# A change to a kernel

A Trainium2 kernel in raw Bass. Each change is traced through the code before it is run; then its result is given, and at the end why.

## The inputs

From the reference program:

~~~python
D_MODEL = 1024
BATCH = 1
SEQ = 1024
DEPTH = 1
GRID_W = 64
CTX_LEN = 256
EPS = 1e-6
CONV_CH = 256
CONV_WIDTH = 31
GDN_HEADS = 4
GDN_DK = 64
GDN_DV = 64
GDN_WIDTH = GDN_HEADS * GDN_DV
GDN_QKV = 2 * GDN_HEADS * GDN_DK + GDN_WIDTH
SHORT_CONV = 5
GDN_CHUNK = 64
HEAD_DIM = 64
ATTN_Q_HEADS = 8
ATTN_KV_HEADS = 2
ATTN_GROUP = ATTN_Q_HEADS // ATTN_KV_HEADS
ATTN_WIDTH = ATTN_Q_HEADS * HEAD_DIM
Q_BLOCK = 128
ROPE_THETA = 10000.0
MIX_WIDTH = CONV_CH + GDN_WIDTH + ATTN_WIDTH
N_GROUPS = 4
EXPERTS_PER_GROUP = 8
N_EXPERTS = N_GROUPS * EXPERTS_PER_GROUP
TOP_K = 2
D_EXPERT = 512
MOE_BLOCK = 128
IN_SIZES = (GDN_QKV, 2 * GDN_HEADS, 2 * GDN_HEADS,
            ATTN_KV_HEADS * HEAD_DIM, ATTN_KV_HEADS * HEAD_DIM,
            CONV_CH, CONV_CH, GDN_WIDTH, ATTN_WIDTH)
CTX_STATE_COLS = GDN_QKV + 4 * GDN_HEADS + 2 * ATTN_KV_HEADS * HEAD_DIM
D_IN = CTX_STATE_COLS + 2 * CONV_CH + GDN_WIDTH + ATTN_WIDTH
kernel_name = "hybrid_conv_deltanet_gqa_hmoe_dit"
~~~

The reference program's inputs, by name, type and shape:

~~~text
x: float32 [1, 1024, 1024]
c: float32 [1, 1024]
ctx: float32 [1, 256, 1024]
c_ctx: float32 [1024]
mod_w: float32 [1, 1024, 6144]
mod_b: float32 [1, 6144]
norm1_g: float32 [1, 1024]
norm2_g: float32 [1, 1024]
w_in: float32 [1, 1024, 2320]
conv_dw_w: float32 [1, 31, 256]
conv_dw_b: float32 [1, 256]
conv_ln_g: float32 [1, 256]
conv_ln_b: float32 [1, 256]
conv_pw_w: float32 [1, 256, 256]
conv_pw_b: float32 [1, 256]
gdn_conv_w: float32 [1, 5, 768]
gdn_a_log: float32 [1, 2, 4]
gdn_dt_bias: float32 [1, 2, 4]
gdn_norm_g: float32 [1, 64]
attn_q_norm_g: float32 [1, 64]
attn_k_norm_g: float32 [1, 64]
w_out: float32 [1, 1024, 1024]
router_group_w: float32 [1, 1024, 4]
router_group_b: float32 [1, 4]
router_expert_w: float32 [1, 1024, 32]
router_expert_b: float32 [1, 32]
expert_w_gate: float32 [1, 32, 1024, 512]
expert_w_up: float32 [1, 32, 1024, 512]
expert_w_down: float32 [1, 32, 512, 1024]
final_norm_g: float32 [1024]
~~~

## The kernel

This version passes the check below. Parts that the changes do not touch are left out, as marked.

~~~python
from contextlib import ExitStack
import concourse.bass as bass
from concourse import mybir
F32 = mybir.dt.float32
F32R = mybir.dt.float32r
I32 = mybir.dt.int32
U32 = mybir.dt.uint32
ALU = mybir.AluOpType
ACT = mybir.ActivationFunctionType
AX = mybir.AxisListType
P = 128
D = 1024
KT = D // P
L, LC = 1024, 256
NT, NCT = L // P, LC // P
TA = NT + NCT
TOK = L + LC
# ... lines 18 to 42 left out
def constants():
# ... lines 44 to 46 left out
    earlier = p < f
# ... lines 48 to 51 left out
    places = [np.repeat(np.resize(np.asarray(v), P)[:, None], P, axis=1) for v in rank_tables()]
    cst = np.concatenate([np.asarray(m, np.float32) for m in wide_masks + narrow + places], axis=1)
    row = np.repeat(np.arange(L // 64), 64).astype(np.float32)
    col = (np.arange(L) % 64).astype(np.float32)
    inv = (10000.0 ** (-np.arange(16, dtype=np.float32) / 16)).astype(np.float32)
    ang = np.stack([row[:, None] * inv, col[:, None] * inv], axis=1)
    cos = np.cos(ang).astype(np.float32)
    sin = np.sin(ang).astype(np.float32)
    ctab = np.stack([cos, cos], axis=2).reshape(L, 64)
    stab = np.stack([-sin, sin], axis=2).reshape(L, 64)
    rope = np.concatenate([ctab, stab], axis=1).astype(np.float32)
# ... lines 63 to 66 left out
def trunk(nc, x, c, ctx_in, c_ctx, mod_w, mod_b, norm1_g, norm2_g, w_in,
# ... lines 68 to 72 left out
    with ctx:
        live = []
        def sem(name):
            live.append(nc.alloc_semaphore(name))
            return live[-1]
# ... lines 78 to 85 left out
        psum = ctx.enter_context(nc.psum_tensor("psum", [P, 8, 512], F32))
        def at(kb, *dims, dt=F32):
            n = 1
            for d in dims:
                n *= d
            o = int(kb * 256)
            v = arena[:, o:o + n] if o < CUT else small[:, o - CUT:o - CUT + n]
            if dt != F32:
                v = v.bitcast(dt)
            if len(dims) == 2:
                v = v.rearrange("p (a b) -> p a b", a=dims[0])
            elif len(dims) == 3:
                v = v.rearrange("p (a b c) -> p a b c", a=dims[0], b=dims[1])
            elif len(dims) == 4:
                v = v.rearrange("p (a b c d) -> p a b c d", a=dims[0], b=dims[1], c=dims[2])
            return v
# ... lines 102 to 122 left out
        cvg = at(186.25, 2, L + CW - 1)
# ... lines 124 to 135 left out
        ropet, cacc, kn = at(149, NT, P), at(131, 2, L), at(51, TA, KVH, HD)
# ... lines 137 to 145 left out
        NX = 19 + NE + 5
        xn_dram = nc.dram_tensor("normed_rows", (L, D), F32).ap()
        y_dram = nc.dram_tensor("expert_out", (NX * P, D), F32).ap()
        gate_dram = nc.dram_tensor("gate_rows", (2, D), F32).ap()
        s_small, s_id = sem("s_small"), sem("s_id")
        s_x = [sem(f"s_x{i}") for i in range(TA)]
        s_w12, s_w12b, s_wkv, s_w3, s_modb = sem("s_w12"), sem("s_w12b"), sem("s_wkv"), sem("s_w3"), sem("s_modb")
        s_ring = [sem(f"s_ring{i}") for i in range(3)]
        s_pads, s_cs = sem("s_pads"), sem("s_cs")
        s_slice, s_modrow, s_cols, s_colv = sem("s_slice"), sem("s_modrow"), sem("s_cols"), sem("s_colv")
        s_gates = sem("s_gates")
        s_modA, s_modD, s_modC, s_row2 = sem("s_modA"), sem("s_modD"), sem("s_modC"), sem("s_row2")
        s_ssq, s_std, s_rstd, s_xn = sem("s_ssq"), sem("s_std"), sem("s_rstd"), sem("s_xn")
        s_pj, s_pja, s_pjd = sem("s_pj"), sem("s_pja"), sem("s_pjd")
        s_tap, s_tapt, s_tapv, s_col, s_gain, s_rope = (sem("s_" + n) for n in ("tap", "tapt", "tapv", "col", "gain", "rope"))
        s_pad2, s_sc, s_silu, s_conv = (sem("s_" + n) for n in ("pad2", "sc", "silu", "conv"))
        s_kv, s_ssk, s_stdk, s_kn = (sem("s_" + n) for n in ("kv", "ssk", "stdk", "kn"))
        s_sqp, s_ssq2, s_std2, s_rec, s_vq, s_pq = (sem("s_" + n) for n in ("sqp", "ssq2", "std2", "rec", "vq", "pq"))
        s_ones, s_mean, s_xc, s_sqc, s_var, s_lstd, s_lrec, s_ln, s_hc = (
            sem("s_" + n) for n in ("ones", "mean", "xc", "sqc", "var", "lstd", "lrec", "ln", "hc"))
        qn = qtok.rearrange("p t (h d) -> p t h d", d=HD)
        idr = at_r("ident_r", 88, P)
        attnT, convT = at(17, 4, L), at(33, 2, L)
# ... lines 169 to 179 left out
        s2_kt, s2_ktv, s2_ktl, s2_zo, s2_zk, s2_zero, s2_idr = (
            sem("s2_" + n) for n in ("kt", "ktv", "ktl", "zo", "zk", "zero", "idr"))
        s2_t, s2_qt, s2_a, s2_nm, s2_row, s2_rowv = (sem("s2_" + n) for n in ("t", "qt", "a", "nm", "row", "rowv"))
        s2_hi, s2_qs, s2_hi2, s2_qs2 = sem("s2_hi"), sem("s2_qs"), sem("s2_hi2"), sem("s2_qs2")
        s2_zrow, s2_fill, s2_pw = sem("s2_zrow"), sem("s2_fill"), sem("s2_pw")
        s2_st, s2_exp, s2_pv, s2_first, s2_add, s2_den, s2_rec, s2_o = (
            sem("s2_" + n) for n in ("st", "exp", "pv", "first", "add", "den", "rec", "o"))
        s2_part = sem("s2_part")
        s2_pwm, s2_out, s2_ev = sem("s2_pwm"), sem("s2_out"), sem("s2_ev")
# ... lines 189 to 220 left out
        def evac_jobs(eng, me, n0, n1):
            for n in range(n0, n1):
# ... lines 223 to 228 left out
                if kind == "xT":
                    a0, na = GROUPS[i]
                    dst, src = hT[:, j, a0 * P:(a0 + na) * P], b[:, 0:na * P]
                    if e == "A":
                        nc.scalar.activation(dst, src, ACT.Copy).then_inc(done, 1)
# ... lines 234 to 250 left out
                elif kind == "kv":
                    nc.scalar.activation(ab[:, i, :], b[:, 0:16], ACT.Copy)
# ... lines 253 to 261 left out
                if e == "A":
                    nc.scalar.activation(dst, src, ACT.Copy).then_inc(done, 1)
# ... lines 264 to 296 left out
        def conformer_step():
# ... lines 298 to 303 left out
            if j == 0:
                nc.vector.wait_ge(s_pjd, evacuated(27 + 4 * m, "D"))
                ins = nc.vector.tensor_scalar(cacc[:, m, :], cvg[:, m, 0:L], dwT[:, m, 0:1], ccol[:, 0, m:m + 1],
                                              ALU.mult, ALU.add)
            else:
                ins = nc.vector.scalar_tensor_tensor(cacc[:, m, :], cvg[:, m, j:j + L], dwT[:, m, j:j + 1],
# ... lines 310 to 333 left out
        def queries(act, n):
# ... lines 335 to 337 left out
            nc.scalar.activation(qT2[n % 4], psum[:, MISC, :], ACT.Copy).then_inc(s2_qt, 1)
# ... lines 339 to 363 left out
        def row_out(act, n):
# ... lines 365 to 367 left out
            nc.scalar.activation(qTm[n % 4], psum[:, MISC, :], ACT.Copy).then_inc(s2_rowv, 1)
# ... lines 369 to 422 left out
        def _(pool):
# ... lines 424 to 434 left out
            for v in (cvg[:, :, 0:15], cvg[:, :, 15 + L:30 + L]):
# ... lines 436 to 471 left out
        def _(act):
# ... lines 473 to 494 left out
            for j in range(2, 4):
                last = nc.scalar.activation(modrow[0:2, j * 512:(j + 1) * 512], psum[32 * j:32 * j + 2, 0, :], ACT.Copy)
# ... lines 497 to 509 left out
            nc.scalar.activation(idr, ident, ACT.Copy).then_inc(s2_idr, 1)
            act.wait_ge(s_ssk, 1)
            nc.scalar.activation(ssh[:, 64:84], ssh[:, 64:84], ACT.Sqrt, bias=eps_h[:, 0:1], scale=1.0 / HD).then_inc(s_stdk, 1)
            def keys_out(g0):
                for g in range(g0, g0 + 3):
# ... lines 515 to 517 left out
                    nc.scalar.activation(kTh[:, v, o:o + w], psum[:, g % 3, 0:w], ACT.Copy).then_inc(s2_ktv, 1)
# ... lines 519 to 837 left out
        def _(sp):
            sp.dma_start(wpw, conv_pw_w.rearrange("a (k p) n -> p (a k) n", p=P)).then_inc(s2_pw, 16)
            sp.wait_ge(s2_zrow, 1)
            sp.dma_start(y_dram.rearrange("(p b) (a n) -> p (b a) n", p=P, n=256),
                         zrow.unsqueeze(1).broadcast_to([P, NX * D // 256, 256])).then_inc(s2_fill, 16)
# ... lines 843 to 903 left out
        def _(act):
# ... lines 905 to 915 left out
            def raw_out(p):
                hh, m = divmod(p, QH // 2)
                act.wait_ge(s2_pv, KTL * (p + 1))
                nc.scalar.activation(attnT[:, m, hh * 512:(hh + 1) * 512], psum[:, 7, :], ACT.Copy).then_inc(s2_ev, 1)
# ... lines 920 to 1068 left out
        gdnT = at(57, 2, L)
# ... lines 1070 to 1081 left out
        early_dram = nc.dram_tensor("early_out", (2, L, 512), F32).ap()
# ... lines 1083 to 1089 left out
        def sems(names):
            return (sem("s3_" + n) for n in names.split())
# ... lines 1092 to 1097 left out
        s3_dlow, s3_dinc, s3_G, s3_Q, s3_L, s3_PT = sems("dlow dinc G Q L PT")
        s3_low = [sem("s3_low0"), sem("s3_low1")]
        s3_sys, s3_base, s3_back, s3_inv = ([sem(f"s3_{n}{g}") for g in range(2)] for n in ("sys", "base", "back", "inv"))
# ... lines 1101 to 1103 left out
        s3_esp, s3_est = ([sem(f"s3_{n}{i}") for i in range(2)] for n in ("esp", "est"))
# ... lines 1105 to 1129 left out
        def inverse_in(eng, g, n):
            s0, ns = SLOTS[g]
            v = (XT_all, X_all)[n]
            for m in range(8):
                rows = bass.AP(inv_h, ((n * 8 + m) * TA + 2 * s0) * 8 * 256, [[16, 16], [256, 16 * ns], [1, 16]])
# ... lines 1135 to 1138 left out
        def _(sp):
# ... lines 1140 to 1147 left out
            def collect(t):
                g = group(t)
                sp.wait_ge(s3_low[t % 2], 16 * (t // 2 + 1))
                for n in range(8):
                    q0 = t % 2 * 64 + n * 8
                    diagonal = bass.AP(low_h, t * P * 512 + n * 16 * 512 + n % 4 * 16, [[64, 8], [512, 16], [1, 16]])
# ... lines 1154 to 1276 left out
        def _(act):
            link = [0]
            def chain(ins):
                link[0] += 1
                bump(act, s3_a, ins, link[0])
            def tokens(t):
                act.wait_ge(s3_tr, 2 * t + 1)
                nc.scalar.activation(tok[:, t, 0:2].rearrange("p a h d -> p (a h d)"), psum[:, 2 * t % 4, :], ACT.Copy
# ... lines 1285 to 1300 left out
            nc.scalar.activation(v[:, :, 0], v[:, :, 0], ACT.Sqrt, bias=e2[:, 1:2], scale=float(HD))
            nc.scalar.activation(v[:, :, 1], v[:, :, 1], ACT.Sqrt, bias=e2[:, 0:1], scale=1.0).then_inc(s3_stdn, 1)
            def transposed(t):
# ... lines 1304 to 1309 left out
                nc.scalar.activation(kqT[:, t % 2, 0:na], psum[:, 0, 0:na * P].rearrange("p (a n) -> p a n", a=na), ACT.Copy)
                nc.scalar.activation(kbT[:, t % 2], psum[:, 1, :].rearrange("p (a n) -> p a n", a=4), ACT.Copy
# ... lines 1312 to 1317 left out
            def early_sums(e):
# ... lines 1319 to 1322 left out
                nc.scalar.activation(early_y(e), psum[:, EARLY_BANK[e], :], ACT.Copy).then_inc(s3_ey, 1)
# ... lines 1324 to 1336 left out
            for t in range(1, TA):
# ... lines 1338 to 1341 left out
                if t <= 5:
                    zeros = ident[:, 0:HD].unsqueeze(1).unsqueeze(1).broadcast_to([P, 2, 8, HD])
                    nc.scalar.activation(XT_all[:, 2 * t - 2:2 * t], zeros, ACT.Copy, scale=0.0).then_inc(s3_clear, 1)
# ... lines 1345 to 1363 left out
            def merged(t, level):
                act.wait_ge(s3_WT, 2 * t + 1 + level)
                for c_ in range(2):
                    last = nc.scalar.activation(WT_[half(c_), t % 2], bank(4 * (t % 2) + c_)[half(c_)], ACT.Copy)
                last.then_inc(s3_WTv, 1)
            def corner(t):
                act.wait_ge(s3_R32, t + 1)
                for c_ in range(2):
                    r = slice(64 * c_ + 32, 64 * c_ + 64)
                    last = nc.scalar.activation(X_all[r, t, 4:8, 0:32], bank(4 * (t % 2) + 2 + c_)[r, 4:8, 0:32], ACT.Copy)
                last.then_inc(s3_T1, 1)
            def outputs(t):
# ... lines 1376 to 1379 left out
                for c_ in range(2):
                    last = nc.scalar.activation(wT_all[:, t, :, half(c_)], bank(b0 + c_)[:, 0:4], ACT.Copy)
                last.then_inc(s3_wv, 1)
                if lat(t):
                    act.wait_ge(s3_u, t + 1)
                    for i in range(2):
                        last = nc.scalar.activation(qgT_all[:, t - NCT, 2 * i:2 * i + 2],
                                                    psum[:, b0 + i, 256:512].rearrange("p (h n) -> p h n", h=2), ACT.Copy)
# ... lines 1388 to 1398 left out
            def chain(ins):
                link[0] += 1
                bump(dve, s3_v, ins, link[0])
# ... lines 1402 to 1535 left out
        def _(pe):
# ... lines 1537 to 1653 left out
            def blocks(b, t, lhs, rhs, which=range(8)):
                for a in which:
# ... lines 1656 to 1744 left out
        xn = [at(4 * t if t < 4 else 25 + 4 * t, D) for t in range(NT)]
        fourth = ExitStack()
        b4 = fourth.enter_context(nc.Block())
        def sems4(names):
            return (sem("s4_" + n) for n in names.split())
# ... lines 1750 to 1753 left out
        s4_ssq, s4_rms, s4_rrms, s4_xn, s4_early0, s4_early1 = sems4("ssq rms rrms xn early0 early1")
# ... lines 1755 to 1793 left out
        def _(act):
            for i in range(4, STEPS):
                for d in range(2):
# ... lines 1797 to 1802 left out
                    nc.scalar.activation(o1s[r, i % 2].rearrange("p h n -> p (h n)"), psum[r, 4 + d, 0:256], ACT.Copy
# ... lines 1804 to 1806 left out
            for n in range(4):
                m, hh = divmod(n, 2)
                act.wait_ge(s4_yt, n + 1)
                nc.scalar.activation(gdnT[:, m, hh * 512:(hh + 1) * 512], psum[:, n, :], ACT.Copy).then_inc(s4_yv, 1)
# ... lines 1811 to 1820 left out
        def _(dve):
            link = [0]
            def chain(ins):
                link[0] += 1
                bump(dve, s4_v, ins, link[0])
# ... lines 1826 to 1871 left out
            def normalise(t):
# ... lines 1873 to 1877 left out
                nc.vector.tensor_scalar(xn[t], x1[:, t], rstd[:, t:t + 1], None, ALU.mult).then_inc(s4_xn, 1)
# ... lines 1879 to 1956 left out
            for n in range(4):
                m, hh = divmod(n, 2)
                for t in range(4):
                    last = nc.tensor.transpose(psum[:, n, t * P:(t + 1) * P],
                                               otok[:, hh * 4 + t, 2 * m:2 * m + 2].rearrange("p h n -> p (h n)"), ident)
                last.then_inc(s4_yt, 1)
            pe.wait_ge(s4_yv, 4)
            for n in range(2 * NT):
                if n >= 4:
                    pe.wait_ge(s4_ev, n - 3)
                    sums(n)
                project(n, late_k).then_inc(s4_mm, 1)
        fourth.close()
        retire_semaphores()
        STEPS6 = [BLOCKS6[b] for b in ORDER6]
        NS = len(STEPS6)
        LOOP_ROW = LOOP_BLOCK * P
        assert sorted(ORDER6) + [LOOP_BLOCK] == list(range(len(BLOCKS6)))
        owner6, final6 = {}, {}
        for s in range(NS):
            for h, (_, _, r) in enumerate(STEPS6[s]):
                owner6.setdefault(r, (s, h))
                final6[r] = s
        loop_rank = BLOCKS6[LOOP_BLOCK][0][2]
        def first_row(s):
            return ORDER6[s] * P
        h2T = at(101, 2, KT, 512)
        wr = at(97, KT, NG + NE)
        lgT = at(98.5, 2, 512)
        lg = at(162, NT, NG + NE)
        gpad, gmax = at(164, NT, 8), at(164.25, NT, 8)
        gidx, gidf = at(164.5, NT, 8, dt=U32), at(164.75, NT, 1)
        gexp, gsum = at(165, NT, NG), at(165.25, NT)
        inG, le = at(166, NT, NE), at(167, NT, NE)
        m1, i1 = at(168, NT, 8), at(168.25, NT, 8, dt=U32)
        m2, i2 = at(168.5, NT, 8), at(168.75, NT, 8, dt=U32)
        sel1, sel2, selS = at(169, NT, NE), at(170, NT, NE), at(171, NT, NE)
        before = at(172, NE, NT + 1)
        chosen, go_on = at(57, NE, NT + 1), at(58.5, NE, NT + 1)
        pos, late = at(174, NT, NE), at(175, NT, NE)
        more = at(176, NE, 8)
        cnt, key, over, nbs, bend, bst, zer = (at(177 + .125 * i, NE) for i in range(7))
        base_cap, diff, ranked = at(178, 2, NE), at(178.25, NE), at(178.375, NE)
        base, cap = base_cap[:, 0], base_cap[:, 1]
        gt, gt2, onehot = (at(179 + .125 * i, NE) for i in range(3))
        keyc, rkc, exf = at(179.5, 1), at(179.53125, 1), at(179.625, NE + 1)
        ended = at(57, NE, NE)
        blkf = at(184, NE)
        slf1, slf2 = at(184.75, NT), at(184.875, NT)
        e_row, g_row, j_row, b_row = at(186, NE), at(186.25, NE), at(186.5, 8), at(186.75, NE)
        rev_row, rev_col, e_col = at(187, NE), at(187.25, 1), at(187.3125, 1)
        rbias = at(188, NG + NE)
        early, ones5 = at(190, P), at(190.5, P)
        places = at(180, 2, P)
        i1f, i2f, e2, wsum = at(191.5, NT, 1), at(191.625, NT, 1), at(191.75, NT), at(191.875, NT)
        w1, w2 = at(202.5, NT), at(202.625, NT)
        slot1, slot2 = at(202.75, NT, dt=I32), at(202.875, NT, dt=I32)
        exs, loop_e, loop_n = at(203, NE, dt=I32), at(203.25, NE + 1, dt=I32), at(203.5, 1, dt=I32)
        NB = NX
        table, loop_rows, loop_mark = at(193, NB, dt=I32), at(193.5, 1, dt=I32), at(193.75, NE + 3)
        loop_zero = at(193.53125, 1, dt=I32)
        loop_y = at(193.5625, NE + 1, dt=I32)
        row_hot, blk, above = at(32, 2, NT, P), at(41, 2, NT, 2, NB), at(60.75, 2, NT, NB + 1)
        blk_id, blk_w = blk[:, :, :, 0], blk[:, :, :, 1]
        NL = NB - LOOP_ROW // P
# ... lines 2022 to 2027 stand in the diff
            return (sem("s5_" + n) for n in names.split())
        s5_wr, s5_early, s5_iota, s5_rows, s5_ex, s5_loop = sems5("wr early iota rows ex loop")
        s5_v, s5_t, s5_ta, s5_td = sems5("v t ta td")
# ... lines 2031 to 2044 stand in the diff
        done6 = {"G": s6_G, "U": s6_U, "D": s6_D}
        from6 = {"G": gw, "U": uw, "D": dw}
        order6 = []
        for s in range(NS + 1):
            for kind, u in (("G", s), ("U", s), ("D", s - 1)):
                if 0 <= u < NS:
                    order6 += [(kind, r) for h, (_, _, r) in enumerate(STEPS6[u]) if owner6[r] == (u, h)]
        order6.pop()
        def released(piece):
            kind, r = piece
            return 3 * final6[r] + {"G": 0, "U": 1, "D": 5}[kind]
        place6, held = {}, [None] * NR
        for piece in order6:
            slot = held.index(None) if None in held else min(range(NR), key=lambda i: released(held[i]))
            before_ = held[slot]
            place6[piece] = slot, (place6[before_][1] if before_ else 0) + 1, before_
            held[slot] = piece
        last_rank, next_rank = STEPS6[NS - 1][0][2], STEPS6[NS - 2][0][2]
        LOOP_SLOT = {kind: place6[kind, r][:2] for kind, r in (("G", last_rank), ("U", last_rank), ("D", next_rank))}
        assert all(held[slot] == (kind, last_rank if kind != "D" else next_rank) for kind, (slot, _) in LOOP_SLOT.items())
        final_slot = min((i for i in range(NR) if i not in [slot for slot, _ in LOOP_SLOT.values()]),
                         key=lambda i: released(held[i]))
        LAST_SLOT = final_slot, place6[held[final_slot]][1] + 1, held[final_slot]
        def expert_in(sp, kind, r):
            slot, n, before_ = place6[kind, r]
            ex = sp.value_load(exs[0:1, r:r + 1], min_val=0, max_val=NE - 1)
            if before_:
                sp.wait_ge(done6[before_[0]], final6[before_[1]] + 1)
            sp.dma_start(ring6[slot], from6[kind][:, bass.ds(ex, 1)].rearrange("p e f -> p (e f)")).then_inc(s6_w[slot], 16)
        EARLY6 = 5
        @b5.sync
        def _(sp):
            sp.dma_start(wr[:, :, 0:NG], router_group_w.rearrange("a (p k) n -> p (a k) n", p=P)).then_inc(s5_wr, 16)
            sp.dma_start(wr[:, :, NG:], router_expert_w.rearrange("a (p k) n -> p (a k) n", p=P)).then_inc(s5_wr, 16)
            sp.dma_start(rbias[:, 0:NG], drow(router_group_b)).then_inc(s5_wr, 16)
            sp.dma_start(rbias[:, NG:], drow(router_expert_b)).then_inc(s5_wr, 16)
            sp.dma_start(early, cst[:, M_EARLY * P:(M_EARLY + 1) * P]).then_inc(s5_early, 16)
            sp.dma_start(places, cst[:, M_PLACES:M_PLACES + 2 * P].rearrange("p (a n) -> p a n", a=2)).then_inc(s5_early, 16)
            for t in range(NT):
                sp.dma_start(xn_dram[t * P:(t + 1) * P, :], xn[t]).then_inc(s5_xn, 16)
            sp.wait_ge(s5_ex, 1)
            sp.wait_ge(s5_l, 2)
            for kind, r in order6[:EARLY6]:
                expert_in(sp, kind, r)
        @b5.gpsimd
        def _(pool):
            e = nc.gpsimd
            e.memset(zer, 0.0)
            e.memset(chosen[:, :, 0:1], 0.0)
            e.memset(go_on[:, :, 0:1], 0.0)
            e.memset(go_on[:, :, 1:], 1.0)
            e.memset(ones5, 1.0)
            e.memset(loop_zero, 0)
            e.memset(gpad, NEG)
            f = dict(allow_small_or_imprecise_dtypes=True)
            e.iota(e_row, [[1, NE]], base=0, channel_multiplier=0, **f)
            e.iota(g_row, [[1, NG], [0, EPG]], base=0, channel_multiplier=0, **f)
            e.iota(j_row, [[P, 8]], base=0, channel_multiplier=0, **f)
            e.iota(b_row, [[1, NE]], base=0, channel_multiplier=0, **f)
            e.iota(rev_row, [[-1, NE]], base=NE - 1, channel_multiplier=0, **f)
            e.iota(rev_col, [[0, 1]], base=NE - 1, channel_multiplier=-1, **f)
            e.iota(blk_edge, [[P, NB + 1]], base=0, channel_multiplier=0, **f)
            e.iota(lane_row, [[1, P]], base=0, channel_multiplier=0, **f)
            e.iota(tok_col, [[P, NT]], base=0, channel_multiplier=1, **f)
            e.iota(e_col, [[0, 1]], base=0, channel_multiplier=1, **f).then_inc(s5_iota, 1)
            e.iota(loop_y, [[1, NE + 1]], base=LOOP_ROW // P - 1, channel_multiplier=0, **f).then_inc(s5_iota, 1)
            pool.wait_ge(s5_iota, 2)
            e.iota(loop_y[:, 0:1], [[0, 1]], base=first_row(NS - 1) // P, channel_multiplier=0, **f).then_inc(s5_iota, 1)
        @b5.scalar
        def _(act):
            for n in range(2 * KT):
                hh, k = divmod(n, KT)
                if k % 2 == 0:
                    act.wait_ge(s5_t, n + 1)
                    nc.scalar.activation(h2T[:, hh, k], psum[:, n % 4, :], ACT.Identity, bias=colB2[:, k:k + 1],
                                         scale=colA2[:, k:k + 1]).then_inc(s5_ta, 1)
            act.wait_ge(s5_lt, 1)
            nc.scalar.activation(lgT[0:NG + NE, 0], psum[0:NG + NE, 4, :], ACT.Copy).then_inc(s5_lta, 1)
            act.wait_ge(s5_le, 1)
            nc.scalar.activation(gexp, gexp, ACT.Exp).then_inc(s5_exp, 1)
# ... lines 2125 to 2132 stand in the diff
        @b5.vector
        def _(dve):
            e = nc.vector
            link = [0]
            def chain(ins):
                link[0] += 1
                bump(dve, s5_v, ins, link[0])
            for n in range(2 * KT):
                hh, k = divmod(n, KT)
                if k % 2:
                    dve.wait_ge(s5_t, n + 1)
                    e.tensor_scalar(h2T[:, hh, k], psum[:, n % 4, :], colA2[:, k:k + 1], colB2[:, k:k + 1],
                                    ALU.mult, ALU.add).then_inc(s5_td, 1)
            ne = NG + NE
            dve.wait_ge(s5_lt, 1)
            e.tensor_copy(lgT[64:64 + ne, 1], psum[64:64 + ne, 5, :]).then_inc(s5_ltd, 1)
            dve.wait_ge(s5_wr, 64)
            dve.wait_ge(s5_iota, 1)
            for hh in range(2):
                dve.wait_ge(s5_l, hh + 1)
                last = e.tensor_tensor(lg[:, 4 * hh:4 * hh + 4], psum[:, 6 - 3 * hh, 0:4 * ne].rearrange("p (t n) -> p t n", t=4),
                                       rbias.unsqueeze(1).broadcast_to([P, 4, ne]), ALU.add)
            chain(last)
            chain(e.tensor_copy(gpad[:, :, 0:NG], lg[:, :, 0:NG]))
            for t in range(NT):
                last = e.max(gmax[:, t], gpad[:, t])
            chain(last)
            for t in range(NT):
                last = e.max_index(gidx[:, t], gmax[:, t], gpad[:, t])
            last.then_inc(s5_ord, 1)
            e.tensor_tensor(gexp, lg[:, :, 0:NG], gmax[:, :, 0:1].broadcast_to([P, NT, NG]), ALU.subtract
                            ).then_inc(s5_le, 1)
            dve.wait_ge(s5_ord, 1)
            chain(e.tensor_copy(gidf, gidx[:, :, 0:1]))
            grow = g_row.unsqueeze(1).broadcast_to([P, NT, NE])
            erow = e_row.unsqueeze(1).broadcast_to([P, NT, NE])
            chain(e.tensor_tensor(inG, grow, gidf.broadcast_to([P, NT, NE]), ALU.is_equal))
            chain(e.tensor_scalar(inG, inG, -NEG, NEG, ALU.mult, ALU.add))
            chain(e.tensor_tensor(le, lg[:, :, NG:], inG, ALU.add))
            for m, i, f_, sel in ((m1, i1, i1f, sel1), (m2, i2, i2f, sel2)):
                for t in range(NT):
                    last = e.max(m[:, t], le[:, t])
                chain(last)
                for t in range(NT):
                    last = e.max_index(i[:, t], m[:, t], le[:, t])
                chain(last)
                chain(e.tensor_copy(f_, i[:, :, 0:1]))
                chain(e.tensor_tensor(sel, erow, f_.broadcast_to([P, NT, NE]), ALU.is_equal))
                if sel is sel1:
                    chain(e.scalar_tensor_tensor(le, sel, NEG, le, ALU.mult, ALU.add))
            m1v, m2v = m1[:, :, 0], m2[:, :, 0]
            e.tensor_tensor(e2, m2v, m1v, ALU.subtract).then_inc(s5_le, 1)
            chain(e.tensor_tensor(selS, sel1, sel2, ALU.add))
            chain(e.tensor_copy(chosen[:, :, 1:], selS.rearrange("p t n -> p n t")))
            e.tensor_tensor_scan(before.rearrange("p n t -> p (n t)"), go_on.rearrange("p n t -> p (n t)"),
                                 chosen.rearrange("p n t -> p (n t)"), 0.0, ALU.mult, ALU.add).then_inc(s5_sel, 1)
            dve.wait_ge(s5_exp, 1)
            chain(e.tensor_reduce(gsum, gexp, AX.X, ALU.add))
            dve.wait_ge(s5_e2, 1)
            chain(e.tensor_scalar(wsum, e2, 1.0, None, ALU.add))
            chain(e.tensor_tensor(wsum, wsum, gsum, ALU.mult))
            chain(e.reciprocal(w1, wsum))
            chain(e.tensor_tensor(w2, w1, e2, ALU.mult))
            dve.wait_ge(s5_rank, 1)
            e.tensor_copy(cnt, psum[:, 7, 256:256 + NE])
            e.scalar_tensor_tensor(key, psum[:, 7, 256:256 + NE], float(NE), rev_row, ALU.mult, ALU.add)
            chain(e.scalar_tensor_tensor(keyc[0:NE], psum[0:NE, 7, 288:289], float(NE), rev_col[0:NE], ALU.mult, ALU.add))
            e.tensor_scalar(gt[0:NE], key[0:NE], keyc[0:NE, 0:1], None, ALU.is_lt).then_inc(s5_gt, 1)
            chain(e.tensor_scalar(gt2[0:NE], key[0:NE], keyc[0:NE, 0:1], None, ALU.is_gt))
            chain(e.tensor_reduce(rkc[0:NE], gt2[0:NE], AX.X, ALU.add))
            e.tensor_scalar(onehot[0:NE], e_row[0:NE], rkc[0:NE, 0:1], None, ALU.is_equal).then_inc(s5_hot, 1)
            dve.wait_ge(s5_rk, 1)
            e.tensor_scalar(ranked[0:NE], psum[0:NE, 6, 0:NE], e_col[0:NE, 0:1], None, ALU.is_equal).then_inc(s5_ranked, 1)
            dve.wait_ge(s5_exf, 1)
            e.tensor_copy(exf[0:1, 0:NE], psum[0:1, 5, 0:NE])
            e.tensor_copy(exs[0:1], psum[0:1, 5, 0:NE]).then_inc(s5_ex, 1)
            dve.wait_ge(s5_place, 1)
            chain(e.tensor_copy(base_cap, psum[:, 6, 64:64 + 2 * NE].rearrange("p (a n) -> p a n", a=2)))
            chain(e.tensor_tensor(over, cnt, cap, ALU.subtract))
            chain(e.tensor_tensor(more, over.unsqueeze(2).broadcast_to([P, NE, 8]),
                                  j_row.unsqueeze(1).broadcast_to([P, NE, 8]), ALU.is_gt))
            chain(e.tensor_reduce(nbs, more, AX.X, ALU.add))
            chain(e.tensor_tensor_scan(bend, nbs, zer, 0.0, ALU.add, ALU.add))
            chain(e.tensor_tensor(bst, bend, nbs, ALU.subtract))
            chain(e.scalar_tensor_tensor(diff, bst, float(P), cap, ALU.mult, ALU.subtract))
            chain(e.scalar_tensor_tensor(diff, diff, float(LOOP_ROW + P), base, ALU.add, ALU.subtract))
            def wide(row):
                return row.unsqueeze(1).broadcast_to([P, NT, NE])
            ranks = psum[:, 7, 0:NT * NE].rearrange("p (t n) -> p t n", t=NT)
            chain(e.tensor_tensor(late, ranks, wide(cap), ALU.is_ge))
            chain(e.tensor_tensor(late, late, wide(diff), ALU.mult))
            chain(e.tensor_tensor(pos, ranks, wide(base), ALU.add))
            chain(e.tensor_tensor(pos, pos, late, ALU.add))
            for sel, sf, slot in ((sel1, slf1, slot1), (sel2, slf2, slot2)):
                chain(e.tensor_tensor(sel, sel, pos, ALU.mult))
                chain(e.tensor_reduce(sf, sel, AX.X, ALU.add))
                e.tensor_copy(slot, sf).then_inc(s5_slot, 1)
            dve.wait_ge(s5_xn, 16 * NT)
            for n, (sf, w) in enumerate(((slf1, w1), (slf2, w2))):
                at_slot = sf.unsqueeze(2)
                chain(e.tensor_tensor(above[:, n], at_slot.broadcast_to([P, NT, NB + 1]),
                                      blk_edge.unsqueeze(1).broadcast_to([P, NT, NB + 1]), ALU.is_ge))
                e.tensor_tensor(blk_w[:, n], above[:, n, :, 0:NB], above[:, n, :, 1:NB + 1], ALU.subtract)
                chain(e.tensor_reduce(blk_no[:, n], above[:, n], AX.X, ALU.add))
                chain(e.tensor_scalar(blk_no[:, n], blk_no[:, n], -float(P), float(P), ALU.mult, ALU.add))
                chain(e.tensor_tensor(lane[:, n], sf, blk_no[:, n], ALU.add))
                e.tensor_tensor(blk_id[:, n], blk_w[:, n], tok_col.broadcast_to([P, NT, NB]), ALU.mult)
                chain(e.tensor_tensor(blk_w[:, n], blk_w[:, n], w.unsqueeze(2).broadcast_to([P, NT, NB]), ALU.mult))
                e.tensor_tensor(row_hot[:, n], lane[:, n].unsqueeze(2).broadcast_to([P, NT, P]),
                                lane_row.unsqueeze(1).broadcast_to([P, NT, P]), ALU.is_equal).then_inc(s5_lane, 1)
            dve.wait_ge(s5_lane, 2)
            chain(e.tensor_tensor(ended[0:1], bend[0:1].unsqueeze(1).broadcast_to([1, NE, NE]),
                                  b_row[0:1].unsqueeze(2).broadcast_to([1, NE, NE]), ALU.is_le))
            chain(e.tensor_reduce(blkf[0:1], ended[0:1], AX.X, ALU.add))
            chain(e.tensor_scalar(blkf[0:1], blkf[0:1], float(NE - 1), None, ALU.min))
            e.tensor_copy(loop_e[0:1, 2:], blkf[0:1, 0:NE - 1])
# ... lines 2249 to 2254 stand in the diff
                hh, k = divmod(n, KT)
                if n >= 4:
                    if n % 2 == 0:
                        pe.wait_ge(s5_ta, n // 2 - 1)
                    else:
                        pe.wait_ge(s5_td, n // 2 - 1)
                for t in range(4):
                    last = nc.tensor.transpose(psum[:, n % 4, t * P:(t + 1) * P],
                                               xn[4 * hh + t][:, k::KT], ident)
                last.then_inc(s5_t, 1)
            pe.wait_ge(s5_wr, 64)
            ne = NG + NE
            pe.wait_ge(s5_ta, KT)
            pe.wait_ge(s5_td, KT)
            for k in range(KT):
                for hh in range(2):
                    last = nc.tensor.matmul(psum[64 * hh:64 * hh + ne, 4 + hh, :], wr[:, k], h2T[:, hh, k],
                                            start=k == 0, stop=k == KT - 1)
            last.then_inc(s5_lt, 1)
            for hh, copied in enumerate((s5_lta, s5_ltd)):
                pe.wait_ge(copied, 1)
                r = slice(64 * hh, 64 * hh + ne)
                for t in range(4):
                    last = nc.tensor.matmul(psum[:, 6 - 3 * hh, t * ne:(t + 1) * ne], lgT[r, hh, t * P:(t + 1) * P], ident[r, r],
                                            start=True, stop=True)
                last.then_inc(s5_l, 1)
            pe.wait_ge(s5_sel, 1)
            pe.wait_ge(s5_early, 32)
            pe.wait_ge(s5_iota, 1)
            nc.tensor.matmul(psum[:, 7, 256:256 + NE], ones5, before[:, :, NT], start=True, stop=True)
            nc.tensor.matmul(psum[0:NE, 7, 288:289], before[:, :, NT], ones5[:, 0:1], start=True, stop=True)
            nc.tensor.matmul(psum[:, 7, 0:NT * NE], early, selS.rearrange("p t n -> p (t n)"), start=True, stop=False)
            nc.tensor.matmul(psum[:, 7, 0:NT * NE], ones5, before[:, :, 0:NT].rearrange("p n t -> p t n"),
                             start=False, stop=True).then_inc(s5_rank, 1)
            pe.wait_ge(s5_gt, 1)
            nc.tensor.matmul(psum[:, 6, 0:NE], ones5[0:NE], gt[0:NE], start=True, stop=True).then_inc(s5_rk, 1)
            pe.wait_ge(s5_hot, 1)
            nc.tensor.matmul(psum[0:1, 5, 0:NE], e_col[0:NE], onehot[0:NE], start=True, stop=True).then_inc(s5_exf, 1)
            pe.wait_ge(s5_ranked, 1)
            for n in range(2):
                last = nc.tensor.matmul(psum[:, 6, 64 + n * NE:64 + (n + 1) * NE], places[0:NE, n], ranked[0:NE], start=True, stop=True)
            last.then_inc(s5_place, 1)
            for n in range(2):
                pe.wait_ge(s5_lane, n + 1)
                for t in range(NT):
                    last = nc.tensor.matmul(psum[:, 4, 0:2 * NB], row_hot[:, n, t], blk[:, n, t].rearrange("p a b -> p (a b)"),
                                            start=n + t == 0, stop=n * NT + t == 2 * NT - 1)
            last.then_inc(s5_tab, 1)
        fifth.close()
        xg = at(177, D)
        xT = at(181, KT, P)
        hid, hT = at(185, FE), at(189, FT, P)
        ye = at(194.5, D)
        gate2 = at(187, 512), at(191, 512)
        sixth = ExitStack()
        b6 = sixth.enter_context(nc.Block())
        def sems6(names):
            return (sem("s6_" + n) for n in names.split())
        s6_X, s6_xA, s6_xD, s6_sg, s6_h, s6_H, s6_hT, s6_yD, s6_yst, s6_g2 = sems6("X xA xD sg h H hT yD yst g2")
        y1, y2 = at(0, NT, D), at(32, NT, D)
        gainF = at(101, D)
        sq7 = at(113, D)
        yo = at(117, NT, D)
        POOL_SUMS = (5, 6)
        PE_SUMS = {0: 0, 2: 2, 4: 6}
        LAST7 = (1, 0, 3, 2, 5, 4, 7, 6)
        def x2(t):
            if t in PE_SUMS:
                return psum[:, PE_SUMS[t]:PE_SUMS[t] + 2, :].rearrange("p a n -> p (a n)")
            return x1[:, t]
        rows_mark, stores_mark = at(194, 1), at(194.125, 1)
        s7_y = [sem(f"s7_y{t}") for t in range(NT)]
        s7_row, s7_sum, s7_pair, s7_pe, s7_x2, s7_ssq, s7_std, s7_rstd, s7_out, s7_st = (
            sem("s7_" + n) for n in "row sum pair pe x2 ssq std rstd out st".split())
        def trips(eng):
            return eng.value_load(loop_n[0:1, 0:1], min_val=1, max_val=NE)
        def row_block(rows, b):
            if isinstance(b, int):
                return rows[b * P:(b + 1) * P, :]
            return rows.rearrange("(b p) n -> b p n", p=P)[bass.ds(b, 1)].rearrange("b p n -> (b p) n")
        def rows_of(s):
            return ORDER6[s] if isinstance(s, int) and s < NS else s + (LOOP_ROW // P - NS)
        @b6.sync
        def _(sp):
            sp.wait_ge(s5_loop, 1)
            for kind, r in order6[EARLY6:]:
                expert_in(sp, kind, r)
            n = trips(sp)
            def loop_in(kind, i, at_):
                slot = LOOP_SLOT[kind][0]
                ex = sp.value_load(loop_e[0:1, bass.ds(at_, 1)], min_val=0, max_val=NE - 1)
                sp.wait_ge(done6[kind], i + (NS if kind != "D" else NS - 1))
                sp.dma_start(ring6[slot], from6[kind][:, bass.ds(ex, 1)].rearrange("p e f -> p (e f)")
                             ).then_inc(s6_w[slot], 16)
            with sp.Fori(0, n) as i:
                loop_in("G", i, i + 1)
                loop_in("U", i, i + 1)
                loop_in("D", i, i)
            ex = sp.value_load(loop_e[0:1, bass.ds(n, 1)], min_val=0, max_val=NE - 1)
            slot, _, before_ = LAST_SLOT
            sp.wait_ge(done6[before_[0]], final6[before_[1]] + 1)
            sp.dma_start(ring6[slot], dw[:, bass.ds(ex, 1)].rearrange("p e f -> p (e f)")).then_inc(s6_w[slot], 16)
            sp.wait_ge(s6_D, n + NS)
            sp.dma_start(gainF, final_norm_g.partition_broadcast(P)).then_inc(s7_row, 16)
            for n, t in enumerate(LAST7):
                sp.wait_ge(s7_out, n + 1)
                sp.dma_start(out[0, t * P:(t + 1) * P, :], yo[:, t]).then_inc(s7_st, 16)
            sp.wait_ge(s7_st, 16 * NT)
        @b6.gpsimd
        def _(pool):
            def rows_in(s):
                b = rows_of(s)
                if isinstance(b, int):
                    which = table[:, b:b + 1]
                else:
                    which = loop_rows
                    col = table[:, bass.ds(b, 1)]
# ... lines 2372 to 2380 stand in the diff
                pool.wait_ge(s6_X, s)
                rows_in(s)
            n = trips(pool)
            with pool.Fori(0, n) as i:
                pool.wait_ge(s6_X, i + (NS + 1))
                rows_in(i + (NS + 1))
            pool.wait_ge(s6_xg, (n + (NS + 1)) * 16)
            nc.gpsimd.tensor_tensor(rows_mark, epst, epst, ALU.add)
            pool.wait_ge(s6_yst, (n + NS) * 16)
            nc.gpsimd.tensor_tensor(stores_mark, epst, epst, ALU.add)
            for t in range(NT):
                for dst, slot in ((y1, slot1), (y2, slot2)):
                    nc.gpsimd.indirect_dma_start(dst[:, t], None, y_dram[:, :],
                                                 bass.IndirectOffsetOnAxis(ap=slot[:, t:t + 1], axis=0)).then_inc(s7_y[t], 16)
            for i, t in enumerate(POOL_SUMS):
                pool.wait_ge(s7_y[t], 32)
                nc.gpsimd.tensor_tensor(y1[:, t], y1[:, t], y2[:, t], ALU.add).then_inc(s7_pair, 1)
        @b6.scalar
        def _(act):
            def tokens(s):
                act.wait_ge(s6_X, s + 1)
                for k in range(4):
                    last = nc.scalar.activation(xT[:, k], psum[:, 2, k * P:(k + 1) * P], ACT.Identity,
                                                bias=colB2[:, k:k + 1], scale=colA2[:, k:k + 1])
                last.then_inc(s6_xA, 1)
            def gate(s):
                act.wait_ge(s6_G, s + 1)
                nc.scalar.activation(hid, psum[:, 0, :], ACT.Silu).then_inc(s6_sg, 1)
            def hidden(s):
                act.wait_ge(s6_H, s + 1)
                nc.scalar.activation(hT, psum[:, 6, :].rearrange("p (k n) -> p k n", k=FT), ACT.Copy).then_inc(s6_hT, 1)
            def result(s):
                act.wait_ge(s6_yD, s + 1)
                if isinstance(s, int):
                    b = first_row(s) // P
                else:
                    b = act.value_load(loop_y[0:1, bass.ds(s - (NS - 1), 1)], min_val=0, max_val=NX - 1)
                act.dma_start(row_block(y_dram, b), ye).then_inc(s6_yst, 16)
            def step(s):
                gate(s)
                tokens(s + 1)
                if not isinstance(s, int) or s:
                    result(s - 1)
                hidden(s)
            for hh in range(2):
                act.dma_start(gate2[hh], drow(gate_dram[1:2, 512 * hh:512 * hh + 512])).then_inc(s6_g2, 16)
            tokens(0)
            for s in range(NS):
                step(s)
            n = trips(act)
            with act.Fori(0, n) as i:
                step(i + NS)
            result(n + (NS - 1))
            adds = [t for t in LAST7 if t not in PE_SUMS]
            for n, t in enumerate(LAST7):
                if t in PE_SUMS:
                    act.wait_ge(s7_pe, list(PE_SUMS).index(t) + 1)
                else:
                    act.wait_ge(s7_x2, adds.index(t) + 1)
                if n:
                    act.wait_ge(s7_ssq, n)
                nc.scalar.activation(sq7, x2(t), ACT.Square, accum_out=ssq[:, t:t + 1]).then_inc(s7_ssq, 1)
                act.wait_ge(s7_ssq, n + 1)
                nc.scalar.activation(rstd[:, t:t + 1], ssq[:, t:t + 1], ACT.Sqrt, bias=epst, scale=1.0 / D).then_inc(s7_std, 1)
        @b6.vector
        def _(dve):
            dve.wait_ge(s5_table, 2)
# ... lines 2448 to 2458 left out
            def result(s, stored):
# ... lines 2460 to 2462 left out
                if isinstance(s, int):
                    w = wtab[:, first_row(s) // P:first_row(s) // P + 1]
                else:
                    w = loop_w[:, bass.ds(s - (NS - 1), 1)]
# ... lines 2467 to 2505 left out
        def _(pe):
            def tokens(s):
                pe.wait_ge(s6_xg, (s + 1) * 16)
                for k in range(KT):
                    last = nc.tensor.transpose(psum[:, 2 + k // 4, (k % 4) * P:(k % 4 + 1) * P], xg[:, k::KT], ident)
# ... lines 2511 to 2596 left out
def kernel(**inputs):
# ... lines 2598 to 2607 left out
    out = nc.dram_tensor("out", (1, L, D), F32, kind="ExternalOutput").ap()
# ... lines 2609 to 2611 left out
~~~

## The check

Each version is built for the chip and then run in the instruction-level simulator with its race detector on. The run must end, and the outputs must be finite and agree with the reference within bounds. A version can fail by a data race, a semaphore race, a deadlock, NaN or inf, wrong values, a read of memory that it has not written, or a refusal by the build. The simulator fills memory that was never written with NaN and refuses most reads of bytes that still belong to an earlier tile.

## Change 1, to the kernel above

~~~diff
--- before.py
+++ after.py
@@ -2022,6 +2022,7 @@
         wtab, loop_w = at(198.5, NB), at(198.75, NL + 1)
         blk_edge, lane_row, tok_col = at(184.25, NB + 1), at(181, P), at(185, NT, 1)
         blk_no, lane = at(185.125, 2, NT), at(185.25, 2, NT)
+        no_row = at(186, NB)
         fifth = ExitStack()
         b5 = fifth.enter_context(nc.Block())
         def sems5(names):
@@ -2031,14 +2032,14 @@
         s5_lt, s5_lta, s5_ltd, s5_l, s5_le, s5_exp, s5_e2 = sems5("lt lta ltd l le exp e2")
         s5_sel, s5_rank, s5_slot, s5_ord = sems5("sel rank slot ord")
         s5_gt, s5_rk, s5_hot, s5_exf, s5_ranked, s5_place = sems5("gt rk hot exf ranked place")
-        s5_xn, s5_lane, s5_tab, s5_table = sems5("xn lane tab table")
+        s5_xn, s5_lane, s5_tab, s5_table, s5_idx = sems5("xn lane tab table idx")
         FT = FE // P
         RING_KB = (16, 97, 113, 129, 145, 0, 32, 48, 161)
         NR = len(RING_KB)
         ring6 = [at(kb, 4096) for kb in RING_KB]
         s6_w = [sem(f"s6_w{i}") for i in range(NR)]
         s6_G, s6_U, s6_D = sem("s6_G"), sem("s6_U"), sem("s6_D")
-        s6_xg, s6_col = sem("s6_xg"), sem("s6_col")
+        s6_xg, s6_col, s6_clear = sem("s6_xg"), sem("s6_col"), sem("s6_clear")
         gw = expert_w_gate.rearrange("a e (p k) f -> p (a e) (k f)", p=P)
         uw = expert_w_up.rearrange("a e (p k) f -> p (a e) (k f)", p=P)
         dw = expert_w_down.rearrange("a e (p k) f -> p (a e) (k f)", p=P)
@@ -2125,8 +2126,7 @@
             act.wait_ge(s5_le, 2)
             nc.scalar.activation(e2, e2, ACT.Exp).then_inc(s5_e2, 1)
             act.wait_ge(s5_tab, 1)
-            nc.scalar.activation(table, psum[:, 4, 0:NB], ACT.Copy).then_inc(s5_table, 1)
-            nc.scalar.activation(wtab, psum[:, 4, NB:2 * NB], ACT.Copy)
+            nc.scalar.activation(wtab, psum[:, 4, NB:2 * NB], ACT.Copy).then_inc(s5_table, 1)
             nc.scalar.activation(loop_w[:, 1:], psum[:, 4, 2 * NB - NL:2 * NB], ACT.Copy)
             b = NB + first_row(NS - 1) // P
             nc.scalar.activation(loop_w[:, 0:1], psum[:, 4, b:b + 1], ACT.Copy).then_inc(s5_table, 1)
@@ -2249,6 +2249,10 @@
             e.tensor_copy(loop_e[0:1, 0:1], exf[0:1, last_rank:last_rank + 1])
             e.tensor_copy(loop_e[0:1, 1:2], exf[0:1, loop_rank:loop_rank + 1])
             e.tensor_scalar(loop_n[0:1], bend[0:1, NE - 1:NE], 1.0, None, ALU.add).then_inc(s5_loop, 1)
+            dve.wait_ge(s5_tab, 1)
+            dve.wait_ge(s5_table, 2)
+            chain(e.tensor_scalar(no_row, psum[:, 4, NB:2 * NB], 0.0, float(4 * NX * P), ALU.is_equal, ALU.mult))
+            e.tensor_tensor(table, no_row, psum[:, 4, 0:NB], ALU.add).then_inc(s5_idx, 1)
         @b5.tensor
         def _(pe):
             for n in range(2 * KT):
@@ -2372,9 +2376,13 @@
                     nc.gpsimd.tensor_tensor(loop_rows, col, loop_zero, ALU.add).then_inc(s6_col, 1)
                     pool.wait_ge(s6_col, s - NS)
                     nc.gpsimd.tensor_tensor(loop_mark[:, bass.ds(s - NS, 1)], epst, epst, ALU.add)
-                nc.gpsimd.indirect_dma_start(xg, None, xn_dram[:, :], bass.IndirectOffsetOnAxis(ap=which, axis=0)
-                                             ).then_inc(s6_xg, 16)
+                nc.gpsimd.indirect_dma_start(xg, None, xn_dram[:, :], bass.IndirectOffsetOnAxis(ap=which, axis=0),
+                                             bounds_check=L - 1, oob_is_err=False).then_inc(s6_xg, 16)
+            pool.wait_ge(s5_loop, 1)
             pool.wait_ge(s5_table, 1)
+            pool.wait_ge(s5_idx, 1)
+            nc.gpsimd.memset(xg, 0.0).then_inc(s6_clear, 1)
+            pool.wait_ge(s6_clear, 1)
             pool.wait_ge(s5_xn, 16 * NT)
             rows_in(0)
             for s in range(1, NS + 1):
~~~

### Trace

1. The hunks, in order.
 - Hunk 1 adds `no_row = at(186, NB)`. NB = NX = 19 + 32 + 5 = 56, so it is 224 bytes per partition, from 186 to 186.21875 KB.
 - Hunk 2 adds the semaphores `s5_idx` and `s6_clear`.
 - Hunk 3 (scalar, block 5) removes the copy into `table`. The first `s5_table` increment moves to the `wtab` copy, and the second stays on `loop_w[:, 0:1]`.
 - Hunk 4 (vector, block 5) adds waits on `s5_tab` and `s5_table`, then two instructions on bank 4 that write `no_row` and `table`, then `s5_idx`.
 - Hunk 5 (pool, block 6) adds `bounds_check=L - 1, oob_is_err=False` to the gather, waits on `s5_loop` and `s5_idx`, and a memset of `xg` with `s6_clear`.

2. Does `no_row` destroy something live? `e_row = at(186, NE)` covers 186 to 186.125, and `g_row` starts at 186.25, so only `e_row` is overlapped. `e_row` is written by the pool iota, which vector waits for with `dve.wait_ge(s5_iota, 1)`. It is read through `erow` in the two selections, and last in `e.tensor_scalar(onehot[0:NE], e_row[0:NE], ...)`. That last read increments `s5_hot`. PE waits for `s5_hot` and then increments `s5_exf`, and vector waits for `s5_exf` long before the new write. The old reads have therefore completed.

3. Is `no_row` itself overwritten too early? `hid = at(185, FE)` with FE = 512 covers 185 to 187. It is written by the scalar engine in `gate(0)`, after `s6_G`. The gate product needs `xT`, which needs the transposes of `xg`, and these wait for `s6_xg` of the first gather. The pool issues that gather after `pool.wait_ge(s5_idx, 1)`, and `s5_idx` sits on the reader of `no_row`. The order holds even if a block end is no barrier. Because `hid` spans 186 in one slice, the arena cut cannot lie inside `no_row`.

4. Bank 4 has three engines around it. PE's last table matmul carries `s5_tab`, and both scalar and vector wait for it. Scalar then reads the bank for `wtab`, `loop_w[:, 1:]` and `loop_w[:, 0:1]`, and only the last brings `s5_table` to 2. Vector reads after `dve.wait_ge(s5_table, 2)`. The Trainium skill says that two engines reading one bank and quadrant at once is itself a collision, so this wait matters. ScalarE's queue is strict FIFO, and the second count is attached to the last reading instruction. Nothing reads the bank beside vector. Later PE work in block 6 starts from `s6_xg`, after `s5_idx`.

5. Are the new vector instructions legal and ordered?
 - `e.tensor_scalar(no_row, psum[:, 4, NB:2 * NB], 0.0, float(4 * NX * P), ALU.is_equal, ALU.mult)` has one PSUM input and an SBUF output of [128, 56].
 - `e.tensor_tensor(table, no_row, psum[:, 4, 0:NB], ALU.add)` has one SBUF and one PSUM input. The Trainium skill's page on PSUM allows at most one tensor input from PSUM on this engine, and there is only one.
 - The read of `no_row` follows a write on the same engine, and the skill says the pipeline drain does not make that safe. The first instruction is inside `chain`, which goes through `bump(dve, s5_v, ins, link[0])`. The body of `bump` is left out. Its call carries the semaphore and the running count, as in the earlier pairs that go through `chain`.
 - The int32 output goes into `table`, 193 to 193.21875, clear of `loop_rows` at 193.5.

6. What values does `table` hold? A filled lane has token id 0 to 1023 and weight w > 0. An empty lane has a one-hot product of zeros only, so both id and weight are exactly 0. For token 0 in a filled lane the weight is not 0, so `no_row` is 0 and the index is 0. For token 1023 the index is 1023, equal to `L - 1` and kept. For an empty lane the index is 4 * 56 * 128 = 28672, above 1023. All are integers below 2^24, exact in fp32.
 Could a real weight equal 0? w1 is a reciprocal of a finite sum, and w2 = w1 * exp(m2 - m1). It reaches 0 only if the two best logits in a group differ by about 90 or more. Such a row would be scaled by 0 anyway, so the result would not change.

7. What happens to a skipped row? With `oob_is_err=False` an out-of-range index leaves the destination row unwritten. At step 0 such a row holds 0.0 from `nc.gpsimd.memset(xg, 0.0)`. At step 1 it holds either that zero or the normalised row of step 0, and in a middle or last loop trip some earlier token's row. All are finite. The rows pass through the expert and `wtab` or `loop_w` scales them by 0, and 0 times a finite value is 0. No `slot1` or `slot2` entry points at an empty lane, so neither the final gather nor the sums see the row. The values that matter do not change. No NaN from unwritten bytes can enter, because the memset covers all 128 partitions and 1024 columns.

8. Does the memset hit live data? `xg` is 177 to 181 KB, which holds `cnt`, `key`, `over`, `nbs`, `bend`, `bst`, `zer`, `base_cap`, `diff`, `ranked`, `gt`, `gt2`, `onehot`, `keyc`, `rkc`, `exf` and `places`. The last readers are the `loop_e` copies from `exf` and the `loop_n` instruction from `bend`, which carries `s5_loop`. The pool now waits for `s5_loop` at 1 and also for `s5_idx`, which is later on the same strict FIFO queue. PE's reads of `places` and `gt` precede `s5_place` and `s5_rk`, which vector waited for earlier. `lane_row` starts at 181 and the ring slot at 161 ends at 177, so neither is touched.

9. Is the memset ordered before the first gather? The DMA writes the same bytes by another path, and issue order would not be enough. `.then_inc(s6_clear, 1)` followed by `pool.wait_ge(s6_clear, 1)` closes it. Later gathers wait for `s6_X` at s, as before, so PE has finished with `xg`.

10. The semaphores in numbers. `s5_table` gets exactly two increments, both from scalar, and the waits are for 1 (pool) and 2 (vector). `s5_idx`, `s5_loop` and `s6_clear` each get one increment and are only waited for at 1. No wait can be met by a different set of increments. The gather still increments `s6_xg` by 16, and the Trainium skill does not say that a dropped row withholds any of it: SWDGE engines all post their count. The total count stays at (n + NS + 1) * 16.

11. Can the new waits close a cycle? Vector waits for `s5_table` 2 from scalar. Scalar waits only for `s5_tab` from PE, and PE waits for `s5_lane` 2, which vector issued before `ended`. No other engine must be passed by vector first. The pool's wait for `s5_idx` depends on none of its own later work. There is no cycle.

12. Who else reads `table`? `which = table[:, b:b + 1]` and `col = table[:, bass.ds(b, 1)]`, both on the pool after `s5_idx`. The loop path copies `col + loop_zero` in int32. The Trainium skill says such an add is exact on GPSIMD, so 28672 survives. Two more semaphores are allocated after `retire_semaphores()`. The full live count rests on omitted lines, but block 5 to 7 names come to well under 100.

13. Weighing: no fault was found. The riskiest new access is the memset of `xg` over block 5's scratch and before the first gather. It is closed by `pool.wait_ge(s5_loop, 1)` with `pool.wait_ge(s5_idx, 1)` on one side and `pool.wait_ge(s6_clear, 1)` on the other. What remains is the exact bounds semantics of the gather, read here as a row index limit. The forecast is that the version passes.

Verdict before the run: it passes the check (chance of passing: 89 in 100).

### Result

The version passed the check. It also gave the right result on a Trainium2 chip.

## Why change 1 passed

A near version failed with a data race:

~~~text
PsumBankConflict: PSUM bank conflict (core 0): Activation READ(psum) and the earlier DVE READ(psum) both use PSUM bank 4, partitions 0-31, and nothing orders them: the earlier instruction is DVE instruction #894 and engine Activation is only synchronized with DVE instructions through #886.
[cut]
~~~

From that version to this one:

~~~diff
--- before.py
+++ after.py
@@ -2251,4 +2251,5 @@
             e.tensor_scalar(loop_n[0:1], bend[0:1, NE - 1:NE], 1.0, None, ALU.add).then_inc(s5_loop, 1)
             dve.wait_ge(s5_tab, 1)
+            dve.wait_ge(s5_table, 2)
             chain(e.tensor_scalar(no_row, psum[:, 4, NB:2 * NB], 0.0, float(4 * NX * P), ALU.is_equal, ALU.mult))
             e.tensor_tensor(table, no_row, psum[:, 4, 0:NB], ALU.add).then_inc(s5_idx, 1)
~~~

Bank 4 is the place where it could most easily have broken. After `s5_tab`, scalar reads it for `wtab`, `loop_w[:, 1:]` and `loop_w[:, 0:1]`, and the change adds two vector reads, for `no_row` and `table`. PE's `s5_tab` orders both readers after the matmuls, but not against each other. `dve.wait_ge(s5_table, 2)` does that: the second increment sits on scalar's last read of the bank.

The near version differs only by that line. Its message names an Activation READ and an earlier DVE READ of bank 4, partitions 0-31, with nothing ordering them. DVE #894 is likely the `no_row` or the `table` instruction, and the Activation side is likely one of the three copies; the message prints no operands. The deciding rule comes from the message and from the PSUM page, which counts read against read by two engines on one bank and quadrant as a collision.

In the kernel before the change only scalar read the table matmuls' result, so this pair did not exist.

Another new overlap, the memset of `xg`, is kept in order by the pool's waits on `s5_loop` and `s5_idx` before it and on `s6_clear` after it. Nothing shows a run without those waits: not run.

The trace in hindsight. The forecast was right. Step 4 decided it: it named scalar and vector reading bank 4 and closed that with `dve.wait_ge(s5_table, 2)`, the very line missing from the near version.

Step 13 called the `xg` memset the riskiest access, while the failure on record is at bank 4. Step 5 rested on the left-out body of `bump`. Step 7 assumed that an out-of-range index leaves its row untouched, and step 10 that a dropped row withholds no part of the 16. The run ended with right values in the simulator and on the chip, so the count and the row limit served this kernel. It does not show that a skipped row stays untouched, since any finite row there is scaled by 0. Step 12's semaphore total depended on left-out lines; the build settled it.

To carry over. When a second engine is given a read of a PSUM bank and quadrant that another engine already reads after the same matmul semaphore, check that something orders the two, such as a wait on the increment of the first reader's last read, since two reads of one bank and quadrant also collide.
